# A change to a kernel

A Trainium2 kernel in raw Bass. Each change is traced through the code before it is run; then its result is given, and at the end why.

## The inputs

From the reference program:

~~~python
D_MODEL = 1024
BATCH = 1
SEQ = 256
DEPTH = 2
N_HEADS = 16
HEAD_DIM = D_MODEL // N_HEADS
N_KV_HEADS = 4
GROUP = N_HEADS // N_KV_HEADS
ROT_DIM = HEAD_DIM // 4
ROPE_THETA = 500000.0
WINDOW = 128
BLOCK = 128
CONV_WIDTH = D_MODEL
CONV_K = 3
D_FF = -(-8 * D_MODEL // (3 * 256)) * 256
Q_W = N_HEADS * HEAD_DIM
KV_W = N_KV_HEADS * HEAD_DIM
IN_COLS = Q_W + 2 * KV_W + 3 * CONV_WIDTH + 2 * D_MODEL
RMS_EPS = 1e-6
NEG_INF = -1e30
CHUNK = 64
N_A_LAYERS = DEPTH // 2
N_B_LAYERS = DEPTH - N_A_LAYERS
EPS = 1e-6
MA_HEADS = 8
MA_QK = 64
MA_V = D_MODEL // MA_HEADS
MA_CONV = 4
MA_QK_COLS = 2 * MA_HEADS * MA_QK
MA_PROJ = MA_QK_COLS + 2 * D_MODEL + 2 * MA_HEADS
SB_HEADS = 16
SB_DIM = D_MODEL // SB_HEADS
SB_BLOCK = 128
PEER_HEADS = 8
PEER_NKEYS = 128
PEER_EXPERTS = PEER_NKEYS * PEER_NKEYS
PEER_QDIM = 256
PEER_TOPK = 16
PEER_BLOCK = 128
_drawn_inputs = setup_inputs
def setup_inputs(seed=0):
    out = dict(first_inputs(seed))
    for name, value in second_inputs(seed + 1).items():
        if name != "x":
            out[name + "_2"] = value
    return out
def setup_inputs(seed=0):
    import zlib
    import numpy as np
    out = dict(_drawn_inputs(seed))
    spreads = {}
    factors = {'attn_sink': 8.0,
     'ada_b_2': 8.0,
     'norm_mix_g_2': 8.0,
     'norm_ffn_g_2': 8.0,
     'ma_hnorm_g_2': 8.0,
     'kv_ada_b_2': 8.0,
     'kv_norm_g_2': 8.0,
     'k_norm_g_2': 8.0,
     'sb_q_norm_g_2': 8.0}
    for name, (base, spread) in spreads.items():
        noise = np.random.default_rng([zlib.crc32(name.encode()), seed]).standard_normal(out[name].shape)
        drawn = base * np.exp(spread * noise) if base else spread * noise
        out[name] = __import__('jax').numpy.asarray(drawn.astype(out[name].dtype))
    for name, factor in factors.items():
        out[name] = (out[name] * factor).astype(out[name].dtype)
    return out
~~~

## The kernel

This version passes the check below. Parts that the changes do not touch are left out, as marked.

~~~python
import math
from contextlib import ExitStack
import numpy as np
import concourse.bass as bass
from concourse import mybir
F32 = mybir.dt.float32
F32R = mybir.dt.float32r
I32 = mybir.dt.int32
U32 = mybir.dt.uint32
ALU = mybir.AluOpType
ACT = mybir.ActivationFunctionType
AX = mybir.AxisListType
P = 128
D = 1024
SEQ = 256
NT = SEQ // P
KC = D // P
DEPTH = 2
# ... lines 19 to 25 left out
FC = D_FF // P
EPS = 1e-6
NEG = -1e30
R = 4
# ... lines 30 to 37 left out
ROOTS = "abs_reciprocal_sqrt_and_small"
D_UNITS = 4 + 4 + 4 + 4 + 4 + FC
A_UNITS = 4 + 2 + 4 + 6 + 4 + 4 + 4 + 4
G_PRE, G_FFN, CONVW = 0, KC, 2 * KC
NCOL = 2 * KC + 3 * KC
LSTM_HEADS, LSTM_QK, LSTM_V, LSTM_CONV = 8, 64, 128, 4
SB_HEADS, SB_DIM = 16, 64
PEER_HEADS, NKEYS, TOPK = 8, 128, 16
# ... lines 46 to 49 left out
PICKS = PEER_HEADS * TOPK
RING = 8
HALF_RING = RING // 2
# ... lines 53 to 59 stand in the diff
    for name, n in steps:
# ... lines 61 to 66 stand in the diff
    return [(("core", i), CORE) for i in range(len(STICK_GROUPS[t]) + 2)]
def plan_of(t):
    out, q, step = ((3, 3, 4), (2, 2, 3))[t]
# ... lines 70 to 88 stand in the diff
def build(nc, ins, out):
    ctx = ExitStack()
    with ctx:
        def sem(name):
            return ctx.enter_context(nc.semaphore(name))
        def psum(name):
            return ctx.enter_context(nc.psum_tensor(name, [P, 512], F32))
        def sb(name, shape, dt=F32, stack=ctx):
# ... lines 97 to 100 left out
        xn = sb("xn", [P, NT, D], F32, normed)
        normed.close()
        flo_b = sb("flo_b", [P, KC, SEQ], F32R)
        hT = sb("hT", [P, KC, SEQ])
# ... lines 105 to 109 left out
        rsb = sb("rsb", [P, 32])
        modA = sb("modA", [P, 5, KC])
        cols = sb("cols", [P, NCOL])
        ssx = sb("ssx", [P, NT])
        rsx = sb("rsx", [P, NT])
# ... lines 115 to 117 left out
        junk = sb("junk", [P, D])
        rsv, rsa = sb("rsv", [P, 32]), sb("rsa", [P, 32])
        first = ExitStack()
        def sa(name, shape, dt=F32):
# ... lines 122 to 130 left out
        def st(name, shape, dt=F32):
# ... lines 132 to 141 left out
        S = st("S", [P, 2, NT, SEQ])
# ... lines 143 to 161 left out
        grows = sb("grows", [P, 3, D])
        lstm = ExitStack()
        def sl(name, shape, dt=F32):
            return sb(name, shape, dt, lstm)
# ... lines 166 to 172 stand in the diff
        vaug = sl("vaug", [P, NT, LSTM_HEADS, LSTM_V + 1])
        so = sl("so", [P, NT, D])
        numS = sl("numS", [P, LSTM_HEADS, NT, LSTM_V + 1])
# ... lines 176 to 180 left out
        dcol = sl("dcol", [P, LSTM_HEADS, NT])
        rcol = sl("rcol", [P, LSTM_HEADS * NT])
        lstm.close()
        def se(name, shape, dt=F32):
            return sb(name, shape, dt)
        keysT = se("keysT", [P, 2, NKEYS])
# ... lines 187 to 189 left out
        sc = se("sc", [P, 2 * PEER_HEADS, NKEYS])
# ... lines 191 to 198 left out
        eidx = se("eidx", [P, NT, PICKS], I32)
# ... lines 200 to 203 left out
        ring_a = wring[:, R2:R].rearrange("p r k n -> p (r k n)").rearrange("p (r d) -> p r d", d=2 * D)
        ring_b = se("ring_b", [P, HALF_RING, 2 * D])
# ... lines 206 to 212 stand in the diff
        early.close()
        qpt = cand[:, :, :].rearrange("p h (a n) -> p (h a) n", a=2)
        def sk(name, shape, dt=F32):
            return sb(name, shape, dt)
        after = sk("after", [P, P])
# ... lines 218 to 228 left out
        pd = [psum("pd0"), psum("pd1")]
# ... lines 230 to 233 left out
        w_free = sem("w_free")
# ... lines 235 to 238 left out
        pd_full, pd_free = sem("pd_full"), sem("pd_free")
        pa_full, pa_free = sem("pa_full"), sem("pa_free")
# ... lines 241 to 266 left out
        cols2_in, lstm_in, stick_in, experts_in = sem("cols2_in"), sem("lstm_in"), sem("stick_in"), sem("experts_in")
        mod_ready = sem("mod_ready")
        grows_ready = sem("grows_ready")
        v_ready = sem("v_ready")
        qk_pre, qk_silu = sem("qk_pre"), sem("qk_silu")
        if_full, if_abs, if_log, if_sum, if_exp = sem("if_full"), sem("if_abs"), sem("if_log"), sem("if_sum"), sem("if_exp")
# ... lines 273 to 279 stand in the diff
        spm_ready, cum_full, cum_read = sem("spm_ready"), sem("cum_full"), sem("cum_read")
        ex_ready, a_exp, a_used = sem("ex_ready"), sem("a_exp"), sem("a_used")
        qp_ready, sc_ready, chosen = sem("qp_ready"), sem("sc_ready"), sem("chosen")
        g_arg, g_exp = sem("g_arg"), sem("g_exp")
        rows_free, wait_seen = sem("rows_free"), sem("wait_seen")
        w2_in, w2_free = [sem("w2_in0"), sem("w2_in1")], sem("w2_free")
        tss_ready, txn_ready, thT_ready = sem("tss_ready"), sem("txn_ready"), sem("thT_ready")
        mixed, experts_done, stick_done = sem("mixed"), sem("experts_done"), sem("stick_done")
        ty_rows, tyT_ready = sem("ty_rows"), sem("tyT_ready")
        row_in = [sem(f"row_in{i}") for i in range(RING)]
# ... lines 290 to 293 left out
        def slot(i):
            return wring[:, i % R]
# ... lines 296 to 305 left out
        def _(sp):
# ... lines 307 to 347 left out
            def small_lstm():
                sp.wait_ge(x_ready, NT * (2 * DEPTH + 1))
# ... lines 350 to 356 stand in the diff
                return [w[:, c * COLS:(c + 1) * COLS].rearrange("(k p) n -> p k n", p=P) for c in range(n)]
            sp.dma_start(cols2[:, :], ins["cols_b"]).then_inc(cols2_in, 16)
            sp.dma_start(adab[:, :], ins["ada_bias"]).then_inc(cols2_in, 16)
            for j, src in enumerate(cols_of("ma_w_in_2", 6) + cols_of("ma_w_out_2", 2) + 2 * cols_of("peer_w_q_2", 4)):
                if j == R:
                    small_lstm()
                if j == SLOTS_B - 4:
                    sp.wait_ge(mixed, 1)
                    sp.dma_start(keysT[:, :, :], ins["keysT"][0]).then_inc(experts_in, 16)
                    sp.dma_start(iota[:, :], ins["c_iota"]).then_inc(experts_in, 16)
                sp.wait_ge(w_free, S2 + j + 1)
                sp.dma_start(slot(j), src).then_inc(w_in_slot[j % R], 16)
            sp.wait_ge(w_free, S2 + SLOTS_B + R)
# ... lines 370 to 394 left out
        def _(pe):
# ... lines 396 to 401 left out
            def weights(l, i):
                pe.wait_ge(w_in_slot[i % R], l * LANDED_LAYER[i % R] + landed(i))
# ... lines 404 to 407 left out
                def mm(out_, lhsT, rhs, start, stop):
                    m = nc.tensor.matmul(out_, lhsT, rhs, start=start, stop=stop)
                    if owed[0] and not stop:
                        m.then_inc(w_free, 1)
                        owed[0] -= 1
                    return m
                def bank_d():
                    u = nd[0]
                    nd[0] += 1
                    pe.wait_ge(pd_free, l * D_UNITS + u + 1)
                    return pd[u % 2]
                def bank_a():
                    u = na[0]
                    na[0] += 1
                    pe.wait_ge(pa_free, l * A_UNITS + u + 1)
                    return pa[u % 2]
# ... lines 424 to 432 left out
                def row_unit(b, i, t, full, release):
                    for k in range(KC):
                        m = mm(b[:, :], hT[:, k, t * P:(t + 1) * P], slot(i)[:, k, :],
                                             start=(k == 0), stop=(k == KC - 1))
                    m.then_inc(full, 1)
                    if release:
                        used_up()
# ... lines 440 to 603 left out
            def bank_d():
                u = nd[0]
                nd[0] += 1
                pe.wait_ge(pd_free, u + 1)
                return pd[u % 2]
            def bank_a():
                u = na[0]
                na[0] += 1
                pe.wait_ge(pa_free, u + 1)
                return pa[u % 2]
            def mm(out_, lhsT, rhs, start, stop):
                m = nc.tensor.matmul(out_, lhsT, rhs, start=start, stop=stop)
                if owed[0] and not stop:
                    m.then_inc(w_free, 1)
                    owed[0] -= 1
# ... lines 619 to 625 stand in the diff
                owed[0] += t
            def col_unit(b, j, half, src, full):
# ... lines 628 to 631 left out
                m.then_inc(full, 1)
                owed[0] += half
            def to_columns(src, bank, full):
                for j in range(KC // 2):
                    b = bank()
                    for i in range(4):
                        c, t = 2 * j + i // 2, i % 2
                        m = nc.tensor.transpose(b[:, i * P:(i + 1) * P], src[:, t, c * P:(c + 1) * P], ident[:, :])
                    m.then_inc(full, 1)
            def tile_columns(bank, full, src):
                for half in range(2):
                    b = bank()
                    for i in range(4):
                        c = 4 * half + i
                        m = nc.tensor.transpose(b[:, i * P:(i + 1) * P], src[:, c * P:(c + 1) * P], ident[:, :])
                    m.then_inc(full, 1)
            def gate_row(c0):
                for half in range(2):
# ... lines 650 to 654 left out
                    m.then_inc(pa_full, 1)
            def gate_rows():
                pe.wait_ge(mod_ready, 1)
                for c0 in (2 * KC, 5 * KC, 11 * KC):
                    gate_row(c0)
            def experts_first():
# ... lines 661 to 691 stand in the diff
            def rows_back(t):
                for half in range(2):
                    b = bank_a()
# ... lines 695 to 708 stand in the diff
            pe.wait_ge(hT_ready, NT * (2 * DEPTH + 1))
# ... lines 710 to 713 left out
            pe.wait_ge(lstm_in, 64)
            for g in range(2):
                for k in range(KC):
# ... lines 717 to 723 stand in the diff
            pe.wait_ge(if_exp, 1)
            for i in range(4):
                src = (gg, gm)[i // 2]
# ... lines 727 to 743 left out
            def lstm_values(h):
                pe.wait_ge(pl_ready, h + 1)
                b = bank_a()
                n = LSTM_V + 1
# ... lines 748 to 766 stand in the diff
                    q = multiplied_rows[0]
                    multiplied_rows[0] += 1
                    if q % PICKS == 0 and tt:
                        pe.wait_ge(sums_read, tt)
                    pe.wait_ge(diag_ready, q + 1)
                    for half in range(2):
                        m = nc.tensor.matmul(pr[half][:, :], diag[:, q % DIAGS, :], row(q)[:, D + half * 512:D + (half + 1) * 512],
                                             start=(q % PICKS == 0), stop=(q % PICKS == PICKS - 1))
                    m.then_inc(rows_free, 1)
                if k == PICKS:
                    pe.drain().then_inc(sums_full, 1)
# ... lines 778 to 788 left out
            def second_layer(t):
# ... lines 790 to 860 left out
                pe.wait_ge(txn_ready, NT + 2 * t + 2)
                tile_columns(bank_d, pd_full, xn[:, t])
                weighted(tt, at["fcol1"])
                pe.wait_ge(thT_ready, NT + 2 * t + 2)
                rows_back(t)
                for j in range(8, 12):
# ... lines 867 to 869 left out
                    for c in range(4):
                        for k in range(KC):
                            i = nc.tensor.matmul(b[:, c * P:(c + 1) * P], wring[:, m % R2, k, c * P:(c + 1) * P], hT[:, k, cut],
                                                 start=(k == 0), stop=(k == KC - 1))
# ... lines 874 to 882 stand in the diff
            weighted(3, PICKS)
        @block.scalar
        def _(act):
            act.sem_inc(pa_free, 2)
            def squares(e):
                nc.scalar.preload_act_table_set(ROOTS)
                for t in range(NT):
# ... lines 890 to 892 left out
                    nc.scalar.activation(rsx[:, t:t + 1], ssx[:, t:t + 1], ACT.Abs_reciprocal_sqrt, bias=EPS, scale=1.0 / D).then_inc(ss_ready, 1)
# ... lines 894 to 897 left out
            with act.Fori(0, DEPTH) as l:
                na = [0]
                def take():
                    u = na[0]
                    na[0] += 1
                    act.wait_ge(pa_full, l * A_UNITS + u + 1)
                    return pa[u % 2][:, :]
# ... lines 905 to 970 left out
                for u in range(FC):
                    if u % 2 == 0:
                        upper_parts(u + 2)
                    act.wait_ge(pd_full, l * D_UNITS + 20 + u + 1)
                    act.wait_ge(silu_free, l * FC + u + 1)
                    nc.scalar.activation(silu[:, u % 2, :], pd[u % 2][:, 0:SEQ], ACT.Silu).then_inc(silu_ready, 1)
# ... lines 977 to 984 left out
            def take():
                u = na[0]
                na[0] += 1
                act.wait_ge(pa_full, u + 1)
# ... lines 989 to 1017 stand in the diff
                    nc.scalar.copy(hrow[:, t, half * 512:(half + 1) * 512], take()).then_inc(pa_free, 1)
            def exponents(n, t, h0, h1):
                act.wait_ge(g_arg, n + 1)
                nc.scalar.activation(wexp[:, t, h0:h1], wexp[:, t, h0:h1], ACT.Exp).then_inc(g_exp, 1)
            gated = [0]
            def gelus(tt, k):
                while gated[0] < (tt * PICKS + k) // PART:
                    g = gated[0]
                    gated[0] += 1
                    p = g * PART % PICKS
                    act.wait_ge(dots_ready, g + 1)
                    nc.scalar.activation(gel[:, p:p + PART], dots[:, p:p + PART], ACT.Gelu)
                    act.drain()
                    for i in range(p, p + PART):
                        nc.scalar.activation(gel[:, i:i + 1], gel[:, i:i + 1], ACT.Copy,
                                             scale=wexp[:, g * PART // PICKS % NT, i // TOPK, i % TOPK:i % TOPK + 1])
                    act.drain()
                    for q in range(g * PART, (g + 1) * PART):
# ... lines 1036 to 1058 stand in the diff
                if h < LSTM_HEADS:
# ... lines 1060 to 1072 stand in the diff
            gelus(1, PLAN[1]["first"])
            def second_layer(t):
                tile_squares(t, experts_done)
                cut = slice(t * P, (t + 1) * P)
                tt, at = 1 + t, PLAN[1 + t]
                gelus(tt, at["col1"])
                for n, dst in enumerate((krow[:, :], vrow[:, t], qrow[:, :])):
                    for j in range(2):
                        nc.scalar.copy(dst[:, j * 512:(j + 1) * 512], take()).then_inc(pa_free, 1)
# ... lines 1082 to 1121 left out
                for j in range(4):
                    nc.scalar.copy(flat(sc[:, 4 * j:4 * j + 4, :]), take()).then_inc(pa_free, 1)
                act.drain().then_inc(sc_ready, 1)
# ... lines 1125 to 1132 left out
        def _(pool):
            pool.wait_ge(c_ready, 1)
            with pool.Fori(0, ADA_CHUNKS // 2) as i:
                for a in range(2):
# ... lines 1137 to 1154 stand in the diff
            dve.sem_inc(cols_free, 1)
# ... lines 1156 to 1164 left out
            def rsqrt(y, total, n, eps=EPS):
# ... lines 1166 to 1181 left out
            def refined(y, v):
                a = rsa[:, 0:1]
                nc.vector.scalar_tensor_tensor(a, y, -0.5, y, ALU.mult, ALU.mult)
                dve.drain()
                nc.vector.tensor_tensor(a, a, v, ALU.mult)
                dve.drain()
                nc.vector.scalar_tensor_tensor(y, a, 1.5, y, ALU.add, ALU.mult)
                dve.drain()
# ... lines 1190 to 1206 left out
                def take():
                    u = nd[0]
                    nd[0] += 1
                    dve.wait_ge(pd_full, l * D_UNITS + u + 1)
                    return pd[u % 2]
# ... lines 1212 to 1381 left out
            def take():
                u = nd[0]
                nd[0] += 1
                dve.wait_ge(pd_full, u + 1)
                return pd[u % 2]
# ... lines 1387 to 1398 left out
            def norm(n, outs):
                normed_rows(2 * DEPTH + n)
                for t in range(NT):
                    cut = slice(t * P, (t + 1) * P)
                    for j in range(2):
                        b = take()
                        for m, dst in outs:
                            for i in range(4):
                                c = 4 * j + i
                                nc.vector.tensor_scalar(dst[:, c, cut], b[:, i * P:(i + 1) * P], modA[:, m, c:c + 1], shift(m)[:, c:c + 1],
                                                        ALU.mult, ALU.add)
# ... lines 1410 to 1432 stand in the diff
                        for i in range(4):
                            c = 4 * half + i
                            nc.vector.tensor_scalar(dst[:, c, :], b[:, i * P:(i + 1) * P], modA[:, m, c:c + 1], shift(m)[:, c:c + 1],
                                                    ALU.mult, ALU.add)
                    dve.drain()
# ... lines 1438 to 1443 stand in the diff
                nc.vector.tensor_reduce(ss, sq.rearrange("p (h d) -> p h d", d=n), AX.X, ALU.add)
                dve.drain()
                rsqrt(rs, ss, n)
                v3 = v.rearrange("p (h d) -> p h d", d=n)
                nc.vector.tensor_tensor(v3, v3, rs.unsqueeze(2).to_broadcast([P, rs.shape[1], n]), ALU.mult)
                dve.drain()
            norm(0, [(0, hT)])
            dve.wait_ge(lstm_in, 64)
# ... lines 1452 to 1454 left out
            for j in range(KC // 2):
                b = take()
                nc.vector.tensor_copy(preT[:, 2 * j:2 * j + 2, LSTM_CONV - 1:], b[:, :].rearrange("p (c n) -> p c n", c=2)).then_inc(pd_free, 1)
# ... lines 1458 to 1489 left out
            dve.wait_ge(gcol_full, 1)
# ... lines 1491 to 1497 stand in the diff
                                                   ALU.subtract, ALU.max)
# ... lines 1499 to 1510 stand in the diff
            nc.vector.tensor_tensor(dcol[:, :, :], dcol[:, :, :], gcol[:, 2:4, :].rearrange("p t h -> p h t"), ALU.max)
# ... lines 1512 to 1533 stand in the diff
                dve.drain()
# ... lines 1535 to 1547 left out
                spread()
# ... lines 1549 to 1556 stand in the diff
                nc.vector.tensor_copy(topf[:, h], topi[:, h])
# ... lines 1558 to 1594 left out
                nc.vector.tensor_tensor(wexp[:, t, h], wexp[:, t, h], wsum[:, h].unsqueeze(2).to_broadcast([P, nh, TOPK]), ALU.mult)
# ... lines 1596 to 1602 stand in the diff
                    m.then_inc(dots_ready, 1)
# ... lines 1604 to 1720 left out
def columns(a):
    return a.reshape(a.shape[:-1] + (-1, P)).swapaxes(-1, -2)
AS_THEY_COME = ["x", "w_in", "attn_sink", "w_attn_proj", "w_conv_proj", "w_out", "g_post_mix",
                "w_gate", "w_up", "w_down", "g_post_ffn", "c_2", "ma_w_in_2", "ma_w_out_2", "kv_w_2", "k_norm_g_2",
                "sb_w_q_2", "sb_q_norm_g_2", "sb_w_out_2", "peer_w_q_2"]
def kernel(**inputs):
# ... lines 1727 to 1729 left out
    sent = {k: a[k] for k in AS_THEY_COME}
# ... lines 1731 to 1733 left out
    sent["cols_b"] = np.concatenate([columns(a["norm_mix_g_2"].reshape(-1)), columns(a["norm_ffn_g_2"].reshape(-1)),
                                     columns(a["kv_norm_g_2"]), lconv], axis=1)
# ... lines 1736 to 1742 stand in the diff
    nc = bacc.Bacc("TRN2", target_bir_lowering=False, num_devices=1)
    arrays, ins = {}, {}
    for name, v in sent.items():
        arrays[f"in_{name}"] = np.ascontiguousarray(v)
        ins[name] = nc.dram_tensor(f"in_{name}", v.shape, mybir.dt.from_np(v.dtype), kind="ExternalInput").ap()
# ... lines 1748 to 1750 left out
~~~

## The check

Each version is built for the chip and then run in the instruction-level simulator with its race detector on. The run must end, and the outputs must be finite and agree with the reference within bounds. A version can fail by a data race, a semaphore race, a deadlock, NaN or inf, wrong values, a read of memory that it has not written, or a refusal by the build. The simulator fills memory that was never written with NaN and refuses most reads of bytes that still belong to an earlier tile. The race detector takes semaphore waits and drains, with what follows from them, as order. Queue order serves between TensorE's matmuls and transposes, except in the row-tile case below; on another engine it does not order a compute instruction's write after an earlier compute instruction's read, whatever the distance. It also counts as data races, when nothing orders them, two engines on one PSUM bank and 32-partition quadrant, reads included; two matmuls from different row tiles of one tiling mode into one bank and quadrant; and two Pool instructions in which different Q7 cores both read or both write the same 16 partitions, the cores being counted from each operand's start partition. A wait on an engine's compute instruction covers its earlier compute instructions. Most reads of SBUF or PSUM bytes last written under another tensor's name are refused, padding included.

## Change 1, to the kernel above

~~~diff
--- before.py
+++ after.py
@@ -53,7 +53,7 @@
 PART = 2
 DIAGS = 8
 CORE = 4
-CHOICES = [[(0, 0, 4), (0, 4, 8)], [(0, 0, 8)], [(1, 0, 8)], [(1, 0, 8)]]
+CHOICES = [[(0, 0, 2), (0, 2, 8)], [(0, 0, 8)], [(1, 0, 8)], [(1, 0, 8)]]
 CHOICES_BEFORE = [0, 2, 3, 4, 5]
 def counted(first, steps):
     out = []
@@ -61,6 +61,12 @@
         first += n
         out.append((name, first))
     return dict(out)
+def entry(q):
+    return q % HALF_RING if q < RING else q % RING
+def ring_use(q):
+    return sum(entry(i) == entry(q) for i in range(q + 1))
+def ring_last(q):
+    return max([i for i in range(max(0, q - RING), q) if entry(i) == entry(q)], default=-1)
 def choice(name, n):
     return [((name, i), n) for i in range(11)]
 def groups_of(t):
@@ -70,19 +76,20 @@
     return counted(0, [("first", 2), ("norm", 2), ("cols", 4), ("col0", 2), ("col1", 2)] + [(("in", j), 3) for j in range(6)]
                    + [("heads", 2)] + groups_of(t) + [("o", 2), ("out0", out), ("out1", out), ("fnorm", 2), ("fcols", 2), ("fcol0", 1), ("fcol1", 1)]
                    + [(("q", j), q) for j in range(4)] + [("keys", 2)] + choice("choose", step))
+EARLY = (0, 2, 4, 6)
 def multiplied(k):
     return k if k == PICKS else max(0, (k - 1) // PART * PART)
 S2 = DEPTH * SLOTS_A
 N_MIX, N_FFN, N_KV, LCONV = 0, 2 * KC, 4 * KC, 5 * KC
 NCOL2 = 5 * KC + LSTM_CONV * KC
 PEER_A_UNITS = 4 + 8 + 8 + 2
-LSTM_A_UNITS = 6 + 8 + LSTM_HEADS + 4
+LSTM_A_UNITS = 6 + 4 + LSTM_HEADS + 4
 TILE_A_UNITS = 10 + 2 + 2 + 2 + 4 + 4
 SLOTS_B, R2, SLOTS_T = 16, 2, 12
 STICK_GROUPS = [[[h + p + 2 * i for i in range(4)] for h in (0, 8) for p in range(2)],
                 [[h + p + 2 * i for i in range(2)] for h in (0, 4, 8, 12) for p in range(2)]]
 STICK_BEFORE = [0, len(STICK_GROUPS[0])]
-PLAN = [counted(0, [(("part", i), n) for i, n in enumerate((0, 0, 0, 2, 0, 2, 2, 2, 2, 2, 2))] + choice("choose", 4)),
+PLAN = [counted(0, [(("part", i), n) for i, n in enumerate((0, 2, 2, 2, 2, 2, 2, 3, 3, 3, 3))] + choice("choose", 4)),
         plan_of(0), plan_of(1), {"first": 2}]
 assert max(max(p.values()) for p in PLAN) <= PICKS
 STICK_FULL = [DEPTH * A_UNITS + LSTM_A_UNITS + PEER_A_UNITS + TILE_A_UNITS * t + 11 for t in range(NT)]
@@ -166,7 +173,7 @@
         biglm = sl("biglm", [P, 3 * P])
         wg = sl("wg", [P, KC, 2 * LSTM_HEADS])
         bif = sl("bif", [LSTM_HEADS, 2])
-        hng = sl("hng", [P, D])
+        hng = sl("hng", [P, KC])
         preT = sl("preT", [P, KC, SEQ + LSTM_CONV - 1])
         lcv = sl("lcv", [P, 2, SEQ])
         qkT = sl("qkT", [P, KC, SEQ])
@@ -206,7 +213,7 @@
         diag = junk[:, :].rearrange("p (r n) -> p r n", n=P)
         assert DIAGS * P == D
         def row(q):
-            return (ring_a, ring_b)[q % RING // HALF_RING][:, q % HALF_RING, :]
+            return (ring_b, ring_a)[entry(q) // HALF_RING][:, entry(q) % HALF_RING, :]
         early = ExitStack()
         qp0 = sb("qp0", [P, NT, 2 * PEER_HEADS, P], F32, early)
         sc1 = sb("sc1", [P, 2 * PEER_HEADS, NKEYS], F32, early)
@@ -273,7 +280,7 @@
         gcol_full, gcol_ready = sem("gcol_full"), sem("gcol_ready")
         m_full, m_read, st_full, st_read = sem("m_full"), sem("m_read"), sem("st_full"), sem("st_read")
         d_pre, d_ready, pl_ready = sem("d_pre"), sem("d_ready"), sem("pl_ready")
-        num_ready, y_rows = sem("num_ready"), sem("y_rows")
+        num_ready, so_ready, y_rows = sem("num_ready"), sem("so_ready"), sem("y_rows")
         yT_ready = sem("yT_ready")
         srow_ready, sqk_ready, sT_ready = sem("srow_ready"), sem("sqk_ready"), sem("sT_ready")
         z_full, z_read, sL_ready = sem("z_full"), sem("z_read"), sem("sL_ready")
@@ -350,7 +357,7 @@
                 sp.dma_start(biglm[:, :], ins["c_biglm"]).then_inc(lstm_in, 16)
                 sp.dma_start(wg[:, :, :], ins["ma_w_in_2"][0, :, 6 * COLS:6 * COLS + 16].rearrange("(k p) n -> p k n", p=P)).then_inc(lstm_in, 16)
                 sp.dma_start(bif[:, :], ins["b_if"]).then_inc(lstm_in, 16)
-                sp.dma_start(hng[:, :], ins["hnorm"].partition_broadcast(P).rearrange("p a n -> p (a n)")).then_inc(lstm_in, 16)
+                sp.dma_start(hng[:, :], ins["hnorm"]).then_inc(lstm_in, 16)
             def cols_of(name, n, l=0):
                 w = ins[name]
                 w = w[l] if len(w.shape) == 3 else w
@@ -619,7 +626,8 @@
                 return m
             def weights(j):
                 pe.wait_ge(w_in_slot[j % R], DEPTH * LANDED_LAYER[j % R] + 16 * (j // R + 1))
-            def row_unit(b, j, t, src, full):
+            def row_unit(b, j, t, src, full, arrived=lambda j: None):
+                arrived(j)
                 for k in range(KC):
                     m = mm(b[:, :], src[:, k, t * P:(t + 1) * P], slot(j)[:, k, :], k == 0, k == KC - 1)
                 m.then_inc(full, 1)
@@ -661,31 +669,45 @@
                 def columns_of_tile(t):
                     pe.wait_ge(txn_ready, t + 1)
                     tile_columns(bank_d, pd_full, xn[:, t])
-                def queries(t, js):
-                    for j in js:
-                        m = NT * 4 + t * 4 + j
-                        weights(m)
-                        b = bank_a()
-                        for c in range(4):
-                            for k in range(KC):
-                                i = mm(b[:, c * P:(c + 1) * P], slot(m)[:, k, c * P:(c + 1) * P], hT[:, k, t * P:(t + 1) * P],
-                                       k == 0, k == KC - 1)
-                        i.then_inc(pa_full, 1)
-                        owed[0] += 1
+                def queries(t, j):
+                    m = NT * 4 + t * 4 + j
+                    weights(m)
+                    b = bank_a()
+                    for c in range(4):
+                        for k in range(KC):
+                            i = mm(b[:, c * P:(c + 1) * P], slot(m)[:, k, c * P:(c + 1) * P], hT[:, k, t * P:(t + 1) * P],
+                                   k == 0, k == KC - 1)
+                    i.then_inc(pa_full, 1)
+                    owed[0] += 1
+                def keys(t, q4):
+                    pe.wait_ge(qp_ready, 4 * t + q4 + 1)
+                    key_bank(lambda hp: qp0[:, t, hp, :], q4)
+                pe.wait_ge(yT_ready, 1)
+                row_unit(bank_d(), 6, 0, hT, pd_full, weights)
+                row_unit(bank_d(), 7, 0, hT, pd_full, weights)
+                pe.wait_ge(yT_ready, 2)
+                row_unit(bank_d(), 6, 1, hT, pd_full)
                 columns_of_tile(0)
+                row_unit(bank_d(), 7, 1, hT, pd_full)
                 pe.wait_ge(thT_ready, 1)
+                queries(0, 0)
                 rows_back(0)
-                queries(0, (0, 1))
+                queries(0, 1)
+                pe.wait_ge(experts_in, 32)
+                keys(0, 0)
+                queries(0, 2)
+                keys(0, 1)
                 columns_of_tile(1)
-                queries(0, (2, 3))
-                pe.wait_ge(experts_in, 32)
-                for t in range(NT):
-                    if t:
-                        pe.wait_ge(thT_ready, t + 1)
-                        rows_back(t)
-                        queries(t, range(4))
-                    pe.wait_ge(qp_ready, t + 1)
-                    key_scores(lambda hp: qp0[:, t, hp, :])
+                queries(0, 3)
+                keys(0, 2)
+                pe.wait_ge(thT_ready, 2)
+                rows_back(1)
+                keys(0, 3)
+                for j in range(4):
+                    queries(1, j)
+                    weighted(0, EARLY[j], False)
+                for q4 in range(4):
+                    keys(1, q4)
                 pe.drain().then_inc(w_free, 1)
                 owed[0] = 0
                 gate_row(8 * KC)
@@ -695,14 +717,15 @@
                     for i in range(4):
                         m = nc.tensor.transpose(b[:, i * P:(i + 1) * P], hT[:, 4 * half + i, t * P:(t + 1) * P], ident[:, :])
                     m.then_inc(pa_full, 1)
+            def key_bank(q, q4):
+                b = bank_a()
+                for i in range(4):
+                    hp = 4 * q4 + i
+                    m = nc.tensor.matmul(b[:, i * P:(i + 1) * P], q(hp), keysT[:, hp % 2, :], start=True, stop=True)
+                m.then_inc(pa_full, 1)
             def key_scores(q):
                 for q4 in range(4):
-                    b = bank_a()
-                    for i in range(4):
-                        hp = 4 * q4 + i
-                        m = nc.tensor.matmul(b[:, i * P:(i + 1) * P], q(hp), keysT[:, hp % 2, :], start=True, stop=True)
-                    m.then_inc(pa_full, 1)
-            gate_rows()
+                    key_bank(q, q4)
             for t in range(NT):
                 pe.wait_ge(xn_ready, NT * 2 * DEPTH + t + 1)
                 tile_columns(bank_d, pd_full, xn[:, t])
@@ -717,7 +740,7 @@
                     m = mm(pr[0][0:LSTM_HEADS, g * SEQ:(g + 1) * SEQ], wg[:, k, g * LSTM_HEADS:(g + 1) * LSTM_HEADS], hT[:, k, :],
                            k == 0, k == KC - 1)
             m.then_inc(if_full, 1)
-            for j in range(2, 6):
+            for j in range(2, 4):
                 weights(j)
                 for t in range(NT):
                     row_unit(bank_a(), j, t, hT, pa_full)
@@ -748,19 +771,27 @@
                 nc.tensor.matmul(b[:, 0:n], Pl[:, h % 2, 0:P], vaug[:, 0, h, :], start=True, stop=True)
                 nc.tensor.matmul(b[:, n:2 * n], Pl[:, h % 2, P:2 * P], vaug[:, 0, h, :], start=True, stop=False)
                 nc.tensor.matmul(b[:, n:2 * n], Pl[:, h % 2, 2 * P:3 * P], vaug[:, 1, h, :], start=False, stop=True).then_inc(pa_full, 1)
+            gate_bank = []
+            def gate_half(h):
+                j, t, first = 4 + h // 4, h // 2 % NT, h % 2 == 0
+                if first:
+                    weights(j)
+                    gate_bank.append(bank_d())
+                for k in range(KC // 2 * (h % 2), KC // 2 * (h % 2 + 1)):
+                    m = mm(gate_bank[-1][:, :], hT[:, k, t * P:(t + 1) * P], slot(j)[:, k, :], k == 0, k == KC - 1)
+                if not first:
+                    m.then_inc(pd_full, 1)
+                    owed[0] += t
             for h in range(LSTM_HEADS + 1):
                 if h < LSTM_HEADS:
                     lstm_scores(h)
                 if h:
+                    gate_half(h - 1)
                     lstm_values(h - 1)
-            pe.wait_ge(y_rows, 1)
-            to_columns(xn, bank_a, pa_full)
-            pe.wait_ge(yT_ready, 1)
+            gate_rows()
             for t in range(NT):
-                for j in (6, 7):
-                    weights(j)
-                    row_unit(bank_d(), j, t, hT, pd_full)
-            experts_first()
+                pe.wait_ge(y_rows, t + 1)
+                tile_columns(bank_a, pa_full, xn[:, t])
             multiplied_rows = [0]
             def weighted(tt, k, late=True):
                 while multiplied_rows[0] < tt * PICKS + (multiplied(k) if late else k):
@@ -874,9 +905,10 @@
                     i.then_inc(pa_full, 1)
                     used2()
                     weighted(tt, at["q", j - 8])
-                pe.wait_ge(qp_ready, NT + t + 1)
+                pe.wait_ge(qp_ready, 4 * NT + t + 1)
                 key_scores(lambda hp: qpt[:, hp, :])
                 weighted(tt, PICKS)
+            experts_first()
             weighted(0, PICKS)
             for t in range(NT):
                 second_layer(t)
@@ -989,29 +1021,40 @@
                 return pa[u % 2][:, :]
             def flat(v):
                 return v.rearrange("p c n -> p (c n)")
-            def columns_out(dst, ready):
-                for j in range(KC // 2):
-                    nc.scalar.copy(flat(dst[:, 2 * j:2 * j + 2, :]), take()).then_inc(pa_free, 1)
-                act.drain().then_inc(ready, 1)
             def experts_first():
-                tile_squares(0, mixed)
+                nc.scalar.preload_act_table_set(ROOTS)
+                for t in range(NT):
+                    tile_squares(t, mixed, True)
+                def query(t, j):
+                    nc.scalar.copy(flat(qp0[:, t, 4 * j:4 * j + 4, :]), take()).then_inc(pa_free, 1)
+                    act.drain().then_inc(qp_ready, 1)
+                def key(t, q4):
+                    nc.scalar.copy(flat((sc, sc1)[t][:, 4 * q4:4 * q4 + 4, :]), take()).then_inc(pa_free, 1)
+                    act.drain().then_inc(sc_ready, 1)
+                query(0, 0)
                 rows_back(0)
-                for t in range(NT):
-                    if t:
-                        rows_back(t)
-                    for j in range(4):
-                        if (t, j) == (0, 1):
-                            tile_squares(1, mixed)
-                        nc.scalar.copy(flat(qp0[:, t, 4 * j:4 * j + 4, :]), take()).then_inc(pa_free, 1)
-                    act.drain().then_inc(qp_ready, 1)
-                    for q4 in range(4):
-                        nc.scalar.copy(flat((sc, sc1)[t][:, 4 * q4:4 * q4 + 4, :]), take()).then_inc(pa_free, 1)
-                    act.drain().then_inc(sc_ready, 1)
+                query(0, 1)
+                key(0, 0)
+                query(0, 2)
+                key(0, 1)
+                query(0, 3)
+                key(0, 2)
+                rows_back(1)
+                key(0, 3)
+                exponents(0, 0, *CHOICES[0][0][1:])
+                for j in range(4):
+                    query(1, j)
+                    gelus(0, EARLY[j])
+                for q4 in range(4):
+                    key(1, q4)
                 for half in range(2):
                     nc.scalar.copy(grows[:, 0, half * 512:(half + 1) * 512], take()).then_inc(pa_free, 1)
-            def tile_squares(t, done):
+            def tile_squares(t, done, seeded=False):
                 act.wait_ge(done, t + 1)
                 nc.scalar.activation(xn[:, t, :], x[:, t, :], ACT.Square, accum_out=ssx[:, t:t + 1])
+                if seeded:
+                    act.drain()
+                    nc.scalar.activation(rsx[:, t:t + 1], ssx[:, t:t + 1], ACT.Abs_reciprocal_sqrt, bias=EPS, scale=1.0 / D)
                 act.drain().then_inc(tss_ready, 1)
             def rows_back(t):
                 for half in range(2):
@@ -1036,23 +1079,24 @@
                         if q >= DIAGS:
                             act.wait_ge(rows_free, q - DIAGS + 1)
                         nc.scalar.activation(diag[:, q % DIAGS, :], ident[:, :], ACT.Copy, scale=gel[:, q % PICKS:q % PICKS + 1]).then_inc(diag_ready, 1)
-            for half in range(6):
-                nc.scalar.copy(grows[:, half // 2, (half % 2) * 512:(half % 2 + 1) * 512], take()).then_inc(pa_free, 1)
-            act.drain().then_inc(grows_ready, 1)
             act.wait_ge(if_abs, 1)
             nc.scalar.activation(ge[:, :], ge[:, :], ACT.Exp, scale=-1.0)
             act.drain()
             nc.scalar.activation(gl[:, :], ge[:, :], ACT.Ln, bias=1.0).then_inc(if_log, 1)
-            for j in range(KC // 2):
+            def silu_columns(j):
                 act.wait_ge(qk_pre, j + 1)
                 nc.scalar.activation(qkT[:, 2 * j:2 * j + 2, :], qkT[:, 2 * j:2 * j + 2, :], ACT.Silu).then_inc(qk_silu, 1)
-            for j in range(2):
-                for t in range(NT):
-                    nc.scalar.copy(vaug[:, t, 4 * j:4 * j + 4, 0:LSTM_V], take().rearrange("p (h v) -> p h v", v=LSTM_V)).then_inc(pa_free, 1)
+            def v_rows(j, t):
+                nc.scalar.copy(vaug[:, t, 4 * j:4 * j + 4, 0:LSTM_V], take().rearrange("p (h v) -> p h v", v=LSTM_V)).then_inc(pa_free, 1)
+            silu_columns(0)
+            v_rows(0, 0)
+            silu_columns(1)
+            v_rows(0, 1)
+            silu_columns(2)
+            silu_columns(3)
+            v_rows(1, 0)
+            v_rows(1, 1)
             act.drain().then_inc(v_ready, 1)
-            for j in range(2):
-                for t in range(NT):
-                    nc.scalar.activation(so[:, t, j * 512:(j + 1) * 512], take(), ACT.Sigmoid).then_inc(pa_free, 1)
             act.wait_ge(if_sum, 1)
             nc.scalar.activation(gm[:, :], gm[:, :], ACT.Exp, scale=-1.0).then_inc(if_exp, 1)
             for h in range(LSTM_HEADS + 1):
@@ -1060,13 +1104,35 @@
                     act.wait_ge(d_pre, h + 1)
                     nc.scalar.activation(Dt[:, h % 2, :], Dt[:, h % 2, :], ACT.Exp, scale=-1.0).then_inc(d_ready, 1)
                 if h:
-                    nc.scalar.copy(numS[:, h - 1].rearrange("p t v -> p (t v)"), take()[:, 0:2 * (LSTM_V + 1)]).then_inc(pa_free, 1)
+                    b = take()
+                    nc.scalar.copy(numS[:, h - 1].rearrange("p t v -> p (t v)"), b[:, 0:2 * (LSTM_V + 1)])
+                    for t in range(NT):
+                        at, i = t * (LSTM_V + 1), (h - 1) * NT + t
+                        m = nc.scalar.activation(junk[:, i % KC * P:(i % KC + 1) * P], b[:, at:at + LSTM_V], ACT.Square, accum_out=rsb[:, i:i + 1])
+                    m.then_inc(pa_free, 1)
+                    act.drain()
+                if h and h % 2 == 0:
+                    u = DEPTH * D_UNITS + 8 + h // 2 - 1
+                    j, t = (h // 2 - 1) // NT, (h // 2 - 1) % NT
+                    act.wait_ge(pd_full, u + 1)
+                    nc.scalar.copy(so[:, t, j * 512:(j + 1) * 512], pd[u % 2][:, :]).then_inc(pd_free, 1)
             act.drain().then_inc(num_ready, 1)
-            columns_out(hT, yT_ready)
+            for t in range(NT):
+                nc.scalar.activation(so[:, t, :], so[:, t, :], ACT.Sigmoid).then_inc(so_ready, 1)
+            for half in range(6):
+                nc.scalar.copy(grows[:, half // 2, (half % 2) * 512:(half % 2 + 1) * 512], take()).then_inc(pa_free, 1)
+            act.drain().then_inc(grows_ready, 1)
+            for t in range(NT):
+                for half in range(2):
+                    b = take()
+                    for i in range(4):
+                        c = 4 * half + i
+                        m = nc.scalar.activation(hT[:, c, t * P:(t + 1) * P], b[:, i * P:(i + 1) * P], ACT.Copy, scale=hng[:, c:c + 1])
+                    m.then_inc(pa_free, 1)
+                act.drain().then_inc(yT_ready, 1)
             experts_first()
-            exponents(0, 0, 0, 4)
             gelus(0, PLAN[0]["part", 7])
-            exponents(1, 0, 4, 8)
+            exponents(1, 0, *CHOICES[0][1][1:])
             gelus(0, PLAN[0]["choose", 7])
             exponents(2, 1, 0, 8)
             gelus(0, PICKS)
@@ -1137,18 +1203,19 @@
                     pool.wait_ge(ada_free, 2 * i + a + 1)
                     pool.sem_inc(wait_seen, 1)
                     pool.dma_start(aring[:, a, :], ins["ada_rows"][bass.ds(2 * i + a, 1)].rearrange("a p n -> p (a n)")).then_inc(ada_in[a], 16)
-            pool.wait_ge(w_free, S2 + SLOTS_B + R)
             for tt in range(DEPTH * NT):
                 for p in range(PICKS):
                     q = tt * PICKS + p
+                    if q == RING + HALF_RING:
+                        pool.wait_ge(w_free, S2 + SLOTS_B + R)
                     for i, (_, h0, _) in enumerate(CHOICES[tt]):
                         if p == h0 * TOPK:
                             pool.wait_ge(chosen, CHOICES_BEFORE[tt] + i + 1)
-                    if q >= RING:
-                        pool.wait_ge(rows_free, q - RING + 1)
+                    if q >= HALF_RING and ring_last(q) >= 0:
+                        pool.wait_ge(rows_free, ring_last(q) + 1)
                     pool.sem_inc(wait_seen, 1)
                     pool.indirect_dma_start(out=row(q), out_offset=None, in_=ins["peer_uv"],
-                                            in_offset=bass.IndirectOffsetOnAxis(ap=eidx[:, tt % NT, p:p + 1], axis=0)).then_inc(row_in[q % RING], 16)
+                                            in_offset=bass.IndirectOffsetOnAxis(ap=eidx[:, tt % NT, p:p + 1], axis=0)).then_inc(row_in[entry(q)], 16)
         @block.vector
         def _(dve):
             dve.sem_inc(pd_free, 2)
@@ -1410,23 +1477,28 @@
                         dve.drain()
                         dve.sem_inc(pd_free, 1)
                     dve.sem_inc(hT_ready, 1)
+            def gated_half(t, g, half):
+                c = slice(half * 512, (half + 1) * 512)
+                b = take()
+                nc.vector.tensor_tensor(xn[:, t, c], b[:, :], grows[:, g, c], ALU.mult).then_inc(pd_free, 1)
+            def gated_sum(t, done):
+                dve.drain()
+                nc.vector.tensor_tensor(x[:, t, :], x[:, t, :], xn[:, t, :], ALU.add).then_inc(done, 1)
             def add_gated(t, g, between, done):
                 for half in range(2):
-                    c = slice(half * 512, (half + 1) * 512)
-                    b = take()
-                    nc.vector.tensor_tensor(xn[:, t, c], b[:, :], grows[:, g, c], ALU.mult).then_inc(pd_free, 1)
+                    gated_half(t, g, half)
                     between(3)
-                dve.drain()
-                nc.vector.tensor_tensor(x[:, t, :], x[:, t, :], xn[:, t, :], ALU.add)
-                dve.drain()
-                dve.sem_inc(done, 1)
-            def tile_norm(t, k, outs, between=lambda n: None):
+                gated_sum(t, done)
+                dve.drain()
+            def tile_normed(t, k, seeded=False):
                 dve.wait_ge(tss_ready, k + 1)
-                rsqrt(rsx[:, t:t + 1], ssx[:, t:t + 1], D)
-                nc.vector.tensor_scalar(xn[:, t, :], x[:, t, :], rsx[:, t:t + 1], None, ALU.mult)
-                dve.drain()
-                dve.sem_inc(txn_ready, 1)
-                between(3)
+                if seeded:
+                    nc.vector.tensor_scalar(rsv[:, 0:1], ssx[:, t:t + 1], 1.0 / D, EPS, ALU.mult, ALU.add)
+                    refined(rsx[:, t:t + 1], rsv[:, 0:1])
+                else:
+                    rsqrt(rsx[:, t:t + 1], ssx[:, t:t + 1], D)
+                nc.vector.tensor_scalar(xn[:, t, :], x[:, t, :], rsx[:, t:t + 1], None, ALU.mult).then_inc(txn_ready, 1)
+            def tile_modulated(outs, between=lambda n: None):
                 for half in range(2):
                     b = take()
                     for m, dst in outs:
@@ -1438,6 +1510,10 @@
                     dve.sem_inc(pd_free, 1)
                     between(2)
                 dve.sem_inc(thT_ready, 1)
+            def tile_norm(t, k, outs, between):
+                tile_normed(t, k)
+                between(3)
+                tile_modulated(outs, between)
             def head_norm(v, sq, ss, rs, gain, n, scale):
                 nc.vector.tensor_tensor(sq, v, v, ALU.mult)
                 dve.drain()
@@ -1491,7 +1567,7 @@
             nc.vector.tensor_copy(gcol[:, :, :].rearrange("p a h -> p (a h)"), pr[1][:, 0:4 * LSTM_HEADS])
             dve.drain()
             dve.sem_inc(gcol_ready, 1)
-            for h in range(LSTM_HEADS):
+            def decay(h):
                 dve.wait_ge(m_full, h + 1)
                 for s_, (a0, a1, m0) in enumerate(((0, SEQ, 0), (SEQ, 3 * P, P))):
                     nc.vector.scalar_tensor_tensor(Dt[:, h % 2, a0:a1], pr[h % 2][:, m0:SEQ], gcol[:, s_, h:h + 1], biglm[:, a0:a1],
@@ -1499,12 +1575,17 @@
                 dve.drain()
                 dve.sem_inc(d_pre, 1)
                 dve.sem_inc(m_read, 1)
+            decay(0)
+            for h in range(LSTM_HEADS):
+                if h + 1 < LSTM_HEADS:
+                    decay(h + 1)
                 dve.wait_ge(d_ready, h + 1)
                 dve.wait_ge(st_full, h + 1)
                 nc.vector.scalar_tensor_tensor(Pl[:, h % 2, :], pr[2 + h % 2][:, 0:3 * P], LSTM_QK ** -0.5, Dt[:, h % 2, :], ALU.mult, ALU.mult)
                 dve.drain()
                 dve.sem_inc(st_read, 1)
                 dve.sem_inc(pl_ready, 1)
+            nd[0] += 4
             dve.wait_ge(num_ready, 1)
             nc.vector.scalar_tensor_tensor(dcol[:, :, :], numS[:, :, :, LSTM_V], -1.0, numS[:, :, :, LSTM_V], ALU.mult, ALU.max)
             dve.drain()
@@ -1512,22 +1593,30 @@
             dve.drain()
             nc.vector.reciprocal(dcol[:, :, :], dcol[:, :, :])
             dve.drain()
+            ratio, squared = dcol[:, :, :].rearrange("p h t -> p (h t)"), rsb[:, 0:LSTM_HEADS * NT]
+            for _ in range(2):
+                nc.vector.tensor_tensor(squared, squared, ratio, ALU.mult)
+                dve.drain()
+            rsqrt(rcol[:, :], squared, LSTM_V)
+            nc.vector.tensor_tensor(ratio, ratio, rcol[:, :], ALU.mult)
+            dve.drain()
             for t in range(NT):
                 nc.vector.tensor_tensor(xn[:, t, :].rearrange("p (h v) -> p h v", v=LSTM_V), numS[:, :, t, 0:LSTM_V],
                                         dcol[:, :, t].unsqueeze(2).to_broadcast([P, LSTM_HEADS, LSTM_V]), ALU.mult)
-            dve.drain()
-            flat_xn = xn[:, :, :].rearrange("p t n -> p (t n)")
-            head_norm(flat_xn, numS[:, :, :, :].rearrange("p h t v -> p (h t v)")[:, 0:NT * D], rsb[:, 0:16], rcol[:, :], None, LSTM_V, 1.0)
-            nc.vector.tensor_tensor(xn[:, :, :], xn[:, :, :], hng[:, :].unsqueeze(1).to_broadcast([P, NT, D]), ALU.mult)
-            dve.drain()
-            nc.vector.tensor_tensor(xn[:, :, :], xn[:, :, :], so[:, :, :], ALU.mult)
-            dve.drain()
-            dve.sem_inc(y_rows, 1)
+                dve.drain()
+                dve.wait_ge(so_ready, t + 1)
+                nc.vector.tensor_tensor(xn[:, t, :], xn[:, t, :], so[:, t, :], ALU.mult).then_inc(y_rows, 1)
             dve.wait_ge(grows_ready, 1)
-            for t in range(NT):
-                add_gated(t, 0, lambda n: None, mixed)
-            for t in range(NT):
-                tile_norm(t, t, [(1, hT[:, :, t * P:(t + 1) * P])])
+            for half in range(2):
+                gated_half(0, 0, half)
+            gated_sum(0, mixed)
+            tile_normed(0, 0, True)
+            gated_half(1, 0, 0)
+            tile_modulated([(1, hT[:, :, 0:P])])
+            gated_half(1, 0, 1)
+            gated_sum(1, mixed)
+            tile_normed(1, 1, True)
+            tile_modulated([(1, hT[:, :, P:SEQ])])
             def top16(src, vals, idxs, heads, spread):
                 for i in heads:
                     nc.vector.max(vals(i)[:, 0:8], src(i))
@@ -1549,8 +1638,7 @@
             def choose(n, t, spread=lambda: None):
                 l, h0, h1 = [c for tile in CHOICES for c in tile][n]
                 own = sc1 if l == 0 and t else sc
-                if h0 == 0:
-                    dve.wait_ge(sc_ready, NT * l + t + 1)
+                dve.wait_ge(sc_ready, 4 * NT + t + 1 if l else 4 * t + h1 // 2)
                 nh, h, p = h1 - h0, slice(h0, h1), slice(h0 * TOPK, h1 * TOPK)
                 top16(lambda i: own[:, i, :], lambda i: top[:, i // 2, i % 2, :],
                       lambda i: topi[:, i // 2, i % 2, :], range(2 * h0, 2 * h1), spread)
@@ -1596,7 +1684,7 @@
                 dve.drain()
             dotted = [0]
             def dot(q):
-                dve.wait_ge(row_in[q % RING], 16 * (q // RING + 1))
+                dve.wait_ge(row_in[entry(q)], 16 * ring_use(q))
                 m = nc.vector.tensor_tensor_reduce(out=row(q)[:, 0:D], in0=row(q)[:, 0:D], in1=hrow[:, q // PICKS % NT, :], scale=1.0,
                                                    scalar=0.0, op0=ALU.mult, op1=ALU.add, accum_out=dots[:, q % PICKS:q % PICKS + 1])
                 if q % PART == PART - 1:
@@ -1736,7 +1824,7 @@
     sent["ada_bias"] = columns(np.concatenate([a["ada_b_2"].reshape(-1), a["kv_ada_b_2"]]))
     sent["ada_rows"] = np.concatenate([a["ada_w_2"].transpose(0, 2, 1).reshape(-1, P, D), a["kv_ada_w_2"].T.reshape(-1, P, D)])
     sent["b_if"] = a["ma_b_if_2"].reshape(2, LSTM_HEADS).T
-    sent["hnorm"] = a["ma_hnorm_g_2"].reshape(1, D)
+    sent["hnorm"] = columns(a["ma_hnorm_g_2"].reshape(D))
     sent["keysT"] = a["peer_sub_keys_2"].transpose(0, 3, 1, 2)
     sent["peer_uv"] = np.concatenate([a["peer_u_2"], a["peer_v_2"]], axis=2).reshape(DEPTH * EXPERTS, 2 * D)
     sent.update(tables())
~~~

### Trace

1. The diff in order.
- CHOICES becomes (0,0,2),(0,2,8). `entry`, `ring_use` and `ring_last` are new. EARLY, LSTM_A_UNITS and the PLAN parts change.
- `hng` shrinks to [P, KC], and `row()` puts `ring_b` first. Semaphore `so_ready` is new, and the `hnorm` DMA is now plain.
- PE: the out-projection, tile columns, queries and keys are interleaved. Gate columns (units 4, 5) move to `pd` inside the head loop. `gate_rows` comes later, and there are early `weighted` calls.
- ACT: the matching order, squares into `rsb`, `so` copied then Sigmoid, `hng` as a scale, a seeded root.
- Pool: the `w_free` wait moves to q=12, and the row semaphores change.
- DVE: `decay` runs one head ahead, the norm is folded into `dcol`, and the gated and norm steps are split.

2. `pa` units. PE in the LSTM part: v rows 4, values 8, gate rows 6, tile columns 4, so 22 = 6+4+8+4. ACT takes 4, 8, 6, 4 in that order. In the expert part PE issues q00, back0 (2), q01, k00, q02, k01, q03, k02, back1 (2), k03, q10–q13, k10–k13, gate row (2). ACT's list is the same, 22 in all, matching PEER_A_UNITS.

3. `pd` units. After 4 tile-column and 4 qk units, gate units are 8..11. D_UNITS is 42, so ACT's `u = DEPTH * D_UNITS + 8 + h // 2 - 1` is 92 at h=2 and 95 at h=8. `gate_half` h=0,1 gives j=4,t=0; h=6,7 gives j=5,t=1. ACT stores 0,0 and 1,1 respectively, which agrees. DVE skips them with `nd[0] += 4`. Can an ACT and a DVE `pd_free` increment be confused? DVE's next one needs unit 12, which PE fills after all gate units, and DVE has waited for `num_ready`. No confusion is possible.

4. `pd` in the expert part. PE: (6,0), (7,0), (6,1), columns0 ×2, (7,1), columns1 ×2. DVE: gated 0/0, 0/1, 1/0, two modulations, gated 1/1, two modulations. Same order.

5. Does `decay(h + 1)` ahead of `Pl` block? It needs the scores of h+1, and PE issues `lstm_scores(h+1)` before `lstm_values(h)`. Values(h) alone need `pl_ready` h+1. ACT's Exp of h+1 needs only `d_pre`, and its take of values h follows. `Dt[(h+1)%2]` was last read by Pl(h-1), drained. `Pl[h%2]` is rewritten after `st_full` h+1, whose PE instruction follows values(h-2). Both are ordered; the interior waits of `lstm_scores` are left out.

6. Folded norm. ACT's `rsb` index is (h-1)*2+t, and `dcol` flattened "(h t)" matches. Squares times ratio twice gives the sum of y². `columns(hnorm)` gives [128, 8] with g[c*128+p], the layout of transposed chunk c, so the ACT scale is right. `junk` and `rsb` writes are drained per head, and `num_ready` precedes the DVE reads. ACT's reads of `hng` follow DVE's `lstm_in` 64 through `d_pre`. `so` is drained before Sigmoid, and DVE waits `so_ready`.

7. Seeded root. `refined` computes y(1.5-0.5vy²). `rsv` is written just before; its first use is the second instruction of `refined`, behind a drain. `tss_ready` covers the ACT seed. This is an ordered Newton step.

8. ACT now waits `mixed` 2 in `tile_squares(1)` before its first query copy. Does that close a cycle? `mixed` 2 needs unit (7,1), which PE issues after columns0. Columns0 needs `txn_ready` 1, which needs only squares of tile 0 and DVE. The banks involved are `pd`, freed by DVE. There is no cycle.

9. Overwrites of `hT` and `xn`. ACT writes `hT` after tile columns, behind all gate matmuls. DVE's modulation of tile 0 writes columns 0:P after PE's (6,0) and (7,0), covered by the columns0 count; the concurrent (7,1) reads columns P:SEQ. Gated halves overwrite `xn` after a `pd_full` that follows both tile transposes. Ordered.

10. SP writes `keysT` and `iota` into space of the closed `lstm` stack at j=12, after `mixed` 1. `mixed` 1 now follows only `yT_ready` 1, while ACT may still read `hng` for tile 1. Can these bytes race? Before j=12 SP passed j=11's `pe`-driven wait `w_free, S2 + 12`, which with the R initial credits means units 0..7 are released. Unit 7's release is attached to a matmul of query(0,0), and PE reached that after `yT_ready` 2. The hazard is closed, whatever the addresses. Weight loads: 12 needs unit 8, paid in query(0,1); 15 needs unit 11, paid in query(1,0). Neither blocks.

11. Ring. q=0..3 use entries 0..3 of `ring_b`; q=4..7 reuse them after rows_free 1..4; q=8..11 after 5..8. q=12..15 are the first uses of `ring_a`: `ring_last` is -1 and the moved `w_free` wait stands at exactly q=12. q=16 takes `ring_last` 8. `ring_use` for entry 0 is 1,2,3,4 at q=0,4,8,16, matching the increments of `row_in[0]`. Pool's early gathers into old LSTM bytes follow `chosen` 1, itself behind `sc_ready` from ACT after all LSTM reads.

12. Do early rows deadlock? EARLY gives 0,2,4,6. PE's `weighted(0,2)` after query(1,1) needs diag 2, from ACT after its query(1,1) copy, from dots 0 and 1, from gathers needing only `chosen` 1. Row 4 needs rows_free 1, given there. Rows 4 and 5 then serve `weighted(0,6)`. Row 10 needs rows_free 7, which comes after `experts_first`; PE reaches it through keys(1) and the gate row, needing only ACT copies. Row 12 needs PE's final drain, likewise. ACT's `gelus` to part 7 (15, so 14 dots) precedes `exponents(1)`, and DVE's parts total 15 by then. Parts end at 24, below head limit 32; choices end at 68, below 128. Bodies of the DVE spread are left out.

13. Counters: `choose` waits 1, 4, then 8 on `sc_ready`, and in the second layer 8+t+1. `key(0,0)` fills hp 0..3, the two heads of the first choice. `qp_ready` becomes 4*NT+t+1. Consistent. `weighted` is defined before `experts_first` is called.

14. Weighing: no fault was found. The riskiest access is SP's `keysT` write into the space of the closed `lstm` stack, closed by `sp.wait_ge(w_free, S2 + j + 1)` at j=11. The residual risk is in left-out lines, chiefly the spread inside `choose` and the callers of `tile_norm`, whose `between` lost its default. The forecast is a pass.

Verdict before the run: it passes the check (chance of passing: 77 in 100).

### Result

The version passed the check. It also gave the right result on a Trainium2 chip.

## Why change 1 passed

A near version failed with a data race:

~~~text
RaceCondition: Single-core race (core 0)
READ(ring_b) without proper synchronization with prior op WRITE(ring_b) that updates row_in1 to 48, but this READ only waited on row_in1 >= 32. The prior op is SDMA packets on SWDGE queue 0 (qPoolDynamic) engines 0,1,2,3,4,5,6,7,8,9,10,11,12,13,14,15 (#121 on engine 0).
Prior Instruction I-9997 :  PL DMACopy out=[dt.float32@ring_b_set+2048:[[8192, 128], [1, 2048]]] in=[dt.float32@in_peer_uv_set:[[2048, 32768], [1, 2048]], dt.int32@eidx_set+9:[[256, 128], [1, 1]], R[Pool_last_index_9995]] queue=qPoolDynamic mode=Copy oob_is_err=True cce_op=AluOpType.bypass single_packet=False ant_dge_precooked=False  update:S[row_in1]+=16
[cut]
~~~

From that version to this one:

~~~diff
--- before.py
+++ after.py
@@ -65,7 +65,7 @@
     return q % HALF_RING if q < RING else q % RING
 def ring_use(q):
-    return sum(entry(i) == entry(q) for i in range(min(q, RING) + 1)) + max(0, q // RING - 1) if q < 2 * RING else ring_use(q - RING) + 1
+    return sum(entry(i) == entry(q) for i in range(q + 1))
 def ring_last(q):
-    return max([i for i in range(max(0, q - 2 * RING), q) if entry(i) == entry(q)], default=-1)
+    return max([i for i in range(max(0, q - RING), q) if entry(i) == entry(q)], default=-1)
 def choice(name, n):
     return [((name, i), n) for i in range(11)]
@@ -84,5 +84,5 @@
 NCOL2 = 5 * KC + LSTM_CONV * KC
 PEER_A_UNITS = 4 + 8 + 8 + 2
-LSTM_A_UNITS = 6 + 8 + LSTM_HEADS + 4
+LSTM_A_UNITS = 6 + 4 + LSTM_HEADS + 4
 TILE_A_UNITS = 10 + 2 + 2 + 2 + 4 + 4
 SLOTS_B, R2, SLOTS_T = 16, 2, 12
~~~

Where it could most easily have broken is the gather ring, whose entries are now unevenly used. Entry 1 of `ring_b` takes q=1, 5, 9 and then 17, because `entry(q)` folds the first eight rows onto four slots. `dot(q)` waits `16 * ring_use(q)`, and `sum(entry(i) == entry(q) for i in range(q + 1))` counts every use up to q, so `ring_use(9)` is 3 and the wait is 48.

The near version counted only `range(min(q, RING) + 1)`, which is 0 to 8, plus `max(0, 9 // 8 - 1)` = 0. That gave 2, a wait of 32. The message agrees: I-9997 gathers with `eidx_set+9` into `ring_b_set+2048`, row 1, raising row_in1 to 48, while the read waited on 32. The reader is likely `dot(9)`; its instruction is cut.

The deciding rule is in the message and in the Trainium skill's DMA page: data has landed only at the full completion count. Reuse itself is held by `pool.wait_ge(rows_free, ring_last(q) + 1)`. The old and new `ring_last` give the same values, since any q from 16 on finds q-8 in both windows and q=12 to 15 find nothing in either.

The trace in hindsight. Step 11 decided it: it ran `entry`, `ring_last` and `ring_use` by hand and matched the `row_in` increments.

Step 11 tested the use count on entry 0 alone. The near formula also gives 1, 2, 3, 4 there at q=0, 4, 8, 16, so that sample would not have shown its fault at q=9; the printed formula is a plain count and holds for each entry.

Step 10 took the R initial credits, and steps 5 and 12 the score waits and the spread, from left-out lines. The pass settles those doubts for the check, and the chip run gave the right result.

To carry over. When a ring's first lap uses fewer entries than later laps, compute the semaphore target for each entry at the first index after the lap changes, here q=9 as well as q=8, and compare it with the number of gathers issued into that entry.
